# A change to a kernel

A Trainium2 kernel in Tile. Each change is traced through the code before it is run; then its result is given, and at the end why.

## The inputs

From the reference program:

~~~python
D_MODEL = 1024
BATCH = 1
SEQ = 512
DEPTH = 2
N_CONV_LAYERS = DEPTH // 2
N_ATTN_LAYERS = DEPTH - N_CONV_LAYERS
N_HEADS = 8
HEAD_DIM = D_MODEL // (2 * N_HEADS)
V_HEAD_DIM = 2 * HEAD_DIM
CONV_WIDTH = 31
FFN_CONV_WIDTH = 3
D_FF = ((8 * D_MODEL // 3 + 255) // 256) * 256
N_BUCKETS = 32
MAX_DISTANCE = 128
MAX_EXACT = N_BUCKETS // 2
Q_BLOCK = 128
EPS = 1e-6
DEPTH_2 = 1
A_HEADS = 8
A_HEAD_DIM = 64
A_WIDTH = A_HEADS * A_HEAD_DIM
IDX_HEADS = 4
IDX_DIM = 64
TOPK_MAX = 256
B_HEADS = 8
B_NOPE_DIM = 64
B_ROPE_DIM = 32
B_QK_DIM = B_NOPE_DIM + B_ROPE_DIM
B_V_DIM = 64
B_WIDTH = B_HEADS * B_V_DIM
Q_LORA = 256
KV_LORA = 128
ROPE_THETA = 10000.0
REL_BUCKETS = 32
REL_MAX_DIST = 128
N_BRANCHES = 2
D_FF_2 = 4 * D_MODEL
NEG_INF = -1e30
IN_SIZES = (A_WIDTH, A_HEAD_DIM, A_HEAD_DIM, IDX_HEADS * IDX_DIM, IDX_DIM, IDX_HEADS,
            Q_LORA, KV_LORA, B_ROPE_DIM, N_BRANCHES * D_MODEL)
D_IN = sum(IN_SIZES)
_drawn_inputs = setup_inputs
def setup_inputs(seed=0):
    out = dict(first_inputs(seed))
    for name, value in second_inputs(seed + 1).items():
        if name != "x":
            out[name + "_2"] = value
    return out
def setup_inputs(seed=0):
    import zlib
    import numpy as np
    out = dict(_drawn_inputs(seed))
    spreads = {}
    factors = {'cm_b1': 4.041,
     'cm_ln_b': 3.046,
     'lam': 3.021,
     'ffn_dwb': 3.052,
     'attn_norm_g_2': 7.311,
     'b_gate_2': 8.0,
     'q_latent_norm_g_2': 8.0,
     'kv_latent_norm_g_2': 8.0,
     'mlp_norm_g_2': 4.028,
     'final_norm_g_2': 2.769}
    for name, (base, spread) in spreads.items():
        noise = np.random.default_rng([zlib.crc32(name.encode()), seed]).standard_normal(out[name].shape)
        drawn = base * np.exp(spread * noise) if base else spread * noise
        out[name] = __import__('jax').numpy.asarray(drawn.astype(out[name].dtype))
    for name, factor in factors.items():
        out[name] = (out[name] * factor).astype(out[name].dtype)
    return out
~~~

## The kernel

This version passes the check below. Parts that the changes do not touch are left out, as marked.

~~~python
from contextlib import ExitStack
import itertools
import math
import concourse.bass as bass
import concourse.tile as tile
from concourse import mybir
from concourse._compat import with_exitstack
F32 = mybir.dt.float32
F32R = mybir.dt.float32r
BF16 = mybir.dt.bfloat16
I32 = mybir.dt.int32
AF = mybir.ActivationFunctionType
ALU = mybir.AluOpType
AX = mybir.AxisListType
PSUM = bass.MemoryType.PSUM
DRAM = bass.MemoryType.DRAM
S = 512
D = 1024
NT = 4
DFF = 2816
NF = DFF // 128
CW = 31
EPS = 1e-6
NEG = -1e30
SENT = -3.0e38
THR = [0, 1, 2, 3, 4, 5, 6, 7, 8, 9, 10, 11, 12, 13, 14, 15,
       16, 19, 21, 24, 27, 31, 35, 40, 46, 52, 59, 67, 77, 87, 99, 113]
LINIT = 0.8 - 0.6 * math.exp(-0.3 * 1)
PE_TAPS = [7, 3, 3, 7, 11, 19, 19, 22]
POOL_TAPS = [2, 3, 3, 1, 5, 0, 2, 2]
START_PAIRS = 3
START_POOL = False
START_GROUPS = [(0, 1), (1, 1), (2, 2), (4, 2), (6, 2)]
DELAY = 18
CONV_MOD = (2, 3, 5, 7)
FFN_MOD = ()
FFN_RATE = 2
INS = ['x', 'mod_w', 'mod_b', 'norm_g', 'cm_b2', 'lam', 'rel_bias', 'positions_2', 'rel_bias_2', 'final_norm_g_2']
class Pair:
    def __init__(self, his, los):
        self.his, self.los = his, los
    def hi(self, k, a=0, b=S):
        return self.his[k // 2][:, k % 2, a:b]
    def lo(self, k, a=0, b=S):
        return self.los[k // 2][:, k % 2, a:b]
class Builder:
    def __init__(self, ctx, tc, t):
        self.tc, self.nc, self.t = tc, tc.nc, t
        E = ctx.enter_context
        self.gp = E(tc.tile_pool(name="g", bufs=48))
        self.cp = E(tc.tile_pool(name="c", bufs=1))
        self.smp = E(tc.tile_pool(name="sm", bufs=24))
        self.pp = E(tc.tile_pool(name="ps", bufs=8, space=PSUM))
        self.dp = E(tc.tile_pool(name="dr", bufs=1, space=DRAM))
        self.uid = 0
        self.pieces = {}
        self.specs, self.aux, _ = piece_list()
        self.n_dma = self.n_split = self.n_got = 0
        self.la, self.ld = 3, 5
        self.bg = []
        self.late = []
        self.delay = DELAY
        self.bgrate = 0
        self.hi_dve = 0
        self.lo_pool = False
        self.branch = False
    def nm(self, p):
        self.uid += 1
        return f"{p}{self.uid}"
    def G(self, shape, dt=F32, n="g"):
        return self.gp.tile(shape, dt, tag="g", name=self.nm(n))
    def C(self, shape, dt=F32, n="c"):
        return self.cp.tile(shape, dt, tag=self.nm("ct"), name=self.nm(n))
    def SM(self, w, dt=F32, n="sm"):
        return self.smp.tile([128, w], dt, tag="sm", name=self.nm(n))
    def PS(self, shape=None, n="ps", dt=F32):
        return self.pp.tile(shape or [128, 512], dt, tag="ps", name=self.nm(n))
    def wap(self, off, shape):
        k, n = shape[1], shape[2]
        return self.t['w_all'][off:off + 128 * k * n].rearrange("(p k n) -> p k n", p=128, k=k)
    def _dma(self):
        i = self.n_dma
        key, shape, off = self.specs[i]
        raw = self.G(shape, n="wr")
        self.nc.sync.dma_start(out=raw, in_=self.wap(off, shape))
        self.pieces[i] = raw
        self.n_dma += 1
# ... lines 88 to 101 left out
    def ahead(self, n=None):
        while self.n_split < min(self.n_got + (self.la if n is None else n), len(self.specs)):
            self._split()
        while self.n_dma < min(self.n_got + self.ld, len(self.specs)):
            self._dma()
    def get(self, key):
        i = self.n_got
        assert self.specs[i][0] == key, (self.specs[i][0], key)
        self.n_got += 1
        self.ahead()
        self.tick()
        return self.pieces.pop(i)
    def tick(self, n=None):
        for _ in range(self.bgrate if n is None else n):
            if self.late and self.late[0][1] <= 0:
                try:
                    next(self.late[0][2])
                except StopIteration:
                    self.late.pop(0)
            for e in self.late:
                e[1] -= 1
            while self.bg:
                try:
                    next(self.bg[0][1])
                    break
                except StopIteration:
                    self.bg.pop(0)
    def finish(self, tag):
        while any(b[0] == tag for b in self.bg):
            t, g = self.bg.pop(0)
            for _ in g:
                pass
        while any(e[0] == tag for e in self.late):
            for _ in self.late.pop(0)[2]:
                pass
    def col(self, name):
        a, n = COLS[name]
        return self.colt[:, a:a + n]
    def rstd(self, ss, n, w=1):
        sd = self.SM(w)
        self.nc.scalar.activation(out=sd, in_=ss, func=AF.Sqrt, scale=1.0 / n, bias=self.eps)
        r = self.SM(w)
        self.nc.vector.reciprocal(out=r, in_=sd)
        return r
    def mm3(self, ps, lh, ll, rh, rl, start, stop):
        mm = self.nc.tensor.matmul
        mm(ps, lh, rh, start=start, stop=False)
        mm(ps, lh, rl, start=False, stop=False)
        mm(ps, ll, rh, start=False, stop=stop)
    def up_mm(self, ps, w, h, a=0, b=S, nk=8, m=128):
        wh, wl = w
        for k in range(nk):
            self.mm3(ps[:m, a:b], wh[:, k, :m], wl[:, k, :m], h.hi(k, a, b), h.lo(k, a, b), k == 0, k == nk - 1)
    def newpair(self, nk, n="h"):
        return Pair([self.G([128, 2, S], F32R, n=n + "h") for _ in range((nk + 1) // 2)],
                    [self.G([128, 2, S], F32R, n=n + "l") for _ in range((nk + 1) // 2)])
    def mac_pool(self, acc, src, s, first=False):
        nc, n = self.nc, src.shape[-1]
        p = acc if first else self.G([128, n], n="mp")
        nc.gpsimd.tensor_tensor(out=p, in0=src, in1=s.to_broadcast([128, n]), op=ALU.mult)
        if not first:
            nc.gpsimd.tensor_tensor(out=acc, in0=acc, in1=p, op=ALU.add)
    def mod_chunk(self, l, j, kind, g=None, act=None):
        nc, t = self.nc, self.t
        acc = self.G([128, 1024], n="macc")
        raws = []
        def load(k):
            r = self.G([128, 1024], n="mraw")
            nc.sync.dma_start(out=r, in_=t['mod_w'][l, k * 128:(k + 1) * 128, j * 1024:(j + 1) * 1024])
            raws.append(r)
        if kind == 'bc':
            nc.gpsimd.memset(acc, 0.0)
            nc.sync.dma_start(out=acc[0:1, :], in_=t['mod_b'][l:l + 1, j * 1024:(j + 1) * 1024])
        load(0)
        yield
        for k in range(8):
            if k + 1 < 8:
                load(k + 1)
            yield
            first = not k and kind == 'col'
            if k in (FFN_MOD if act is None else act):
                p = acc if first else self.G([128, 1024], n="mp")
                nc.scalar.activation(out=p, in_=raws[k], func=AF.Copy, scale=self.cact[:, k:k + 1])
                if not first:
                    nc.gpsimd.tensor_tensor(out=acc, in0=acc, in1=p, op=ALU.add)
            else:
                self.mac_pool(acc, raws[k], self.cact[:, k:k + 1], first)
            yield
        if kind == 'bc':
            gb = self.G([128, 1024], n="gbc")
            nc.sync.dma_start(out=gb, in_=g.partition_broadcast(128))
        self.late.append([f'm{l}{j}', self.delay, self.mod_end(l, j, kind, g, acc, gb if kind == 'bc' else None)])
    def mod_end(self, l, j, kind, g, acc, gb):
        nc = self.nc
        if kind == 'col':
            ps = self.PS([128, 8])
            for k in range(8):
                nc.tensor.matmul(ps[:, k:k + 1], acc[:, k * 128:(k + 1) * 128], self.ones[:, 0:1], start=True, stop=True)
            yield
            self.mod[l, j] = self.mod_fin(ps, l, j, g, 0, 8)
        else:
            for hf in range(2):
                ps = self.PS()
                nc.tensor.matmul(ps, self.ones, acc[:, hf * 512:hf * 512 + 512], start=True, stop=True)
                yield
                nc.vector.tensor_mul(gb[:, hf * 512:hf * 512 + 512], ps, gb[:, hf * 512:hf * 512 + 512])
            self.mod[l, j] = gb
        yield
    def mod_fin(self, ps, l, j, g, k0, n, o=None):
        nc = self.nc
        if o is None:
            o = self.C([128, 8], n="mcol")
        oo = o[:, k0:k0 + n]
        nc.vector.tensor_add(oo, ps, self.col(('mb', l, j))[:, k0:k0 + n])
        if g is not None:
            nc.vector.scalar_tensor_tensor(out=oo, in0=oo, scalar=1.0, in1=g[:, k0:k0 + n], op0=ALU.add, op1=ALU.mult)
        return o
    def sumsq(self, src, ss, n=1024):
        self.nc.scalar.activation(out=self.junk[:, :n], in_=src, func=AF.Square, accum_out=ss)
    def xr_of(self, tok, spill=True):
        nc = self.nc
        ss = self.SM(1)
        self.sumsq(self.x[tok], ss)
        r = self.rstd(ss, D)
        xr = self.G([128, 1024], n="xr")
        nc.vector.tensor_scalar(out=xr, in0=self.x[tok], scalar1=r, scalar2=None, op0=ALU.mult)
        if spill:
            nc.scalar.dma_start(out=self.xd[tok * 128:tok * 128 + 128, :], in_=self.x[tok])
        self.x[tok] = None
        self.xsrc[tok] = self.xd if spill else self.t['x'][0]
        return xr
    def reload(self):
        for tok in range(NT):
            if self.x[tok] is None:
                self.x[tok] = self.G([128, D], n="x")
                self.nc.scalar.dma_start(out=self.x[tok], in_=self.xsrc[tok][tok * 128:tok * 128 + 128, :])
    def transp(self, src, nb=8):
        out = []
        for q in range((nb + 3) // 4):
            ps = self.PS([128, 4, 128])
            for i in range(min(4, nb - 4 * q)):
                k = 4 * q + i
                self.nc.tensor.transpose(ps[:, i, :], src[:, k * 128:(k + 1) * 128], self.ident)
            out.append(ps)
        return out
    def evac_mod(self, ps, tok, h, A, sh):
        nc = self.nc
        hf = self.G([128, 8, 128], n="hf")
        for k in range(8):
            nc.scalar.activation(out=hf[:, k, :], in_=ps[k // 4][:, k % 4, :], func=AF.Identity,
                                 scale=A[:, k:k + 1], bias=sh[:, k:k + 1])
        self.put(hf, tok, h)
    def put(self, hf, tok, h):
        nc = self.nc
        s = slice(tok * 128, tok * 128 + 128)
        for q in range(4):
            nc.vector.tensor_copy(h.his[q][:, :, s], hf[:, 2 * q:2 * q + 2, :])
            nc.vector.tensor_sub(h.los[q][:, :, s], hf[:, 2 * q:2 * q + 2, :], h.his[q][:, :, s])
    def evac_gain(self, ps, tok, h, g):
        hf = self.G([128, 8, 128], n="hf")
        for k in range(8):
            gk = g[:, k:k + 1] if g.shape[1] > 1 else g[:, 0:1]
            self.nc.scalar.activation(out=hf[:, k, :], in_=ps[k // 4][:, k % 4, :], func=AF.Copy, scale=gk)
        self.put(hf, tok, h)
# ... lines 266 to 278 left out
    def down(self, act, nk, key, half0, chain, T, E, tail=4, bias=None, early=False, tokens=None):
        nc = self.nc
        pk = list(range(0, nk, 2))
        def mm(ps, tok, w, k0, n):
            a, b = tok * 128, tok * 128 + 128
            for i in range(n):
                k = k0 + i
                self.mm3(ps, act.hi(k, a, b), act.lo(k, a, b), w[0][:, i, :], w[1][:, i, :],
                         k == 0 and bias is None, k == nk - 1)
        def begin(ps, half):
            if bias is not None:
                for i, bt in enumerate(bias):
                    nc.tensor.matmul(ps, self.ones1r, bt[:, half * 512:half * 512 + 512], start=i == 0, stop=False)
        if early:
            self.reload()
        ps = [self.PS(n="acc") for _ in range(NT)]
# ... lines 295 to 319 left out
        ps = [self.PS(n="acc") for _ in range(NT)]
# ... lines 321 to 329 left out
        def part(tok, a, b):
            if not head and a == 0:
                begin(ps[tok], 1)
            for w, k0, n in ws[a:b]:
                mm(ps[tok], tok, w, k0, n)
# ... lines 335 to 349 left out
    def down8(self, act, key, chain, T, E, bias=None, pre=None):
# ... lines 351 to 355 left out
        for tok in range(NT):
# ... lines 357 to 361 left out
            for half in range(2):
                p = self.PS(n="acc")
                ps.append(p)
                if half and not tok:
                    ws += [self.get((key, 1, k0)) for k0 in range(0, 8, 2)]
                if bias is not None:
                    for i, bt in enumerate(bias):
                        nc.tensor.matmul(p, self.ones1r, bt[:, half * 512:half * 512 + 512], start=i == 0, stop=False)
                for k in range(8):
                    w = ws[half * 4 + k // 2]
# ... lines 372 to 384 left out
    def start_units(self, units, h, T, E, nA=4, first=2):
        ps = []
        for i in range(nA):
            key, m, post = units[i]
            w = self.get(key)
            p = self.PS(n="up")
            ps.append((w, p, m, post))
            self.up_mm(p, w, h, 0, 256, m=m)
            if i == 0 and first == 2:
# ... lines 394 to 402 left out
    def units(self, units, h):
        for key, m, post in units:
            w = self.get(key)
            p = self.PS(n="up")
            self.up_mm(p, w, h, m=m)
            post(p)
GATE_ORDER = [8, 9, 10, 11, 12, 13, 14, 15, 0, 1, 2, 3, 4, 5, 6, 7]
def piece_list():
    P, lay, aux = [], [], {}
    off = [0]
    def add(key, shape, fn):
        P.append((key, shape, off[0]))
        lay.append(fn)
        off[0] += shape[0] * shape[1] * shape[2]
    def up(key, w, cols, nk=8):
        def fn(i):
            v = w(i).reshape(nk, 128, -1).transpose(1, 0, 2)
            return [v[:, :, c0:c0 + n] for c0, n in cols]
        add(key, [128, nk, sum(n for _, n in cols)], fn)
    def down(key, w, nk):
        for half in range(2):
            for k0 in range(0, nk, 2):
                n = min(2, nk - k0)
                add((key, half, k0), [128, n, 512], lambda i, k0=k0, n=n, half=half: [
                    w(i)[k0 * 128:(k0 + n) * 128, half * 512:half * 512 + 512].reshape(n, 128, 512).transpose(1, 0, 2)])
    W = START_PAIRS * 128
# ... lines 429 to 435 left out
    def ffn(l):
        for j in range(NF):
            up(('fi', l, 'g', j), lambda i: i['ffn_w_in'][l], [(j * 128, 128)])
            up(('fi', l, 'v', j), lambda i: i['ffn_w_in'][l], [(DFF + j * 128, 128)])
        down(('fo', l), lambda i: i['ffn_w_out'][l], NF)
# ... lines 441 to 447 left out
    def wi(i):
        return i['w_in_2'][0]
# ... lines 450 to 456 left out
    def uq(i, a, e):
        return [i['w_uq_2'][0].reshape(2, 128, 8, 96)[:, :, :, a:e].transpose(1, 0, 2, 3).reshape(128, 2, 8 * (e - a))]
# ... lines 459 to 478 left out
    for k0, nk in START_GROUPS:
        for c in (1, 0):
            for r in range(nk):
                up(('m0', c, k0, r), lambda i, r=r, nk=nk: i['mod_w'][0, r * 512:r * 512 + 1024 // nk],
                   [(c * 1024 + k0 * 128, nk * 128)], nk=8 // nk)
    for key, shape, o in P[n:]:
        aux[key] = (o, shape)
    return P[:n], aux, lay
COL_VECS = [('c', 8, lambda i: i['c'][0]), ('n00', 8, lambda i: i['norm_g'][0, 0]),
# ... lines 488 to 490 left out
            ('taps', 8 * CW, lambda i: i['cm_dw'][0].reshape(-1)),
            ('n02', 8, lambda i: i['norm_g'][0, 2]), ('n10', 8, lambda i: i['norm_g'][1, 0]),
            ('n12', 8, lambda i: i['norm_g'][1, 2]), ('kvg', 8, lambda i: i['kv_norm_g']),
            (('mb', 0, 4), 8, lambda i: i['mod_b'][0, 4096:5120]), (('mb', 0, 3), 8, lambda i: i['mod_b'][0, 3072:4096]),
# ... lines 495 to 501 left out
COLS, NCOL = {}, 0
# ... lines 503 to 506 left out
def layout(inputs):
    import numpy as np
    P, aux, lay = piece_list()
    parts = []
    for fn in lay:
        v = fn(inputs)
        parts.append(np.ascontiguousarray(v[0] if len(v) == 1 else np.concatenate(v, axis=-1)).reshape(-1))
    d = {n: np.ascontiguousarray(inputs[n]) for n in INS}
    d['w_all'] = np.concatenate(parts)
    d['cols'] = np.ascontiguousarray(np.concatenate([f(inputs).reshape(n, 128).T for _, n, f in COL_VECS], axis=1))
    d.update(_consts())
    return d
# ... lines 519 to 521 left out
def tile_model(ctx, tc, t, out, stop=None):
    b = Builder(ctx, tc, t)
    with tc.manual_schedule():
        try:
            program(b, t, out, stop)
        except Stop:
            pass
def program(b, t, out, stop):
    nc = b.nc
    ng = t['norm_g']
    def dump():
        b.reload()
        for tok in range(NT):
            nc.sync.dma_start(out=out[0, tok * 128:tok * 128 + 128, :], in_=b.x[tok])
        raise Stop
    b.ident = b.C([128, 128], n="ident")
    b.colt = b.C([128, NCOL], n="cols")
    nc.sync.dma_start(out=b.colt[:, 0:NCOL0], in_=t['cols'][:, 0:NCOL0])
    nc.sync.dma_start(out=b.ident, in_=t['k_ident'])
    b.ones = b.C([128, 128], n="ones")
    nc.vector.memset(b.ones, 1.0)
# ... lines 543 to 547 left out
    b.xd = b.dp.tile([S, D], F32, name="xd")
    b.mod = {}
    b.cact = b.C([128, 8], n="cact")
    nc.scalar.activation(out=b.cact, in_=b.col('c'), func=AF.Silu)
    h = b.newpair(8)
    A0, sh0 = b.C([128, 8], n="mcol"), b.C([128, 8], n="mcol")
    raws, accs, group = {}, {}, {}
    for k0, nk in START_GROUPS:
        for i in range(nk):
            group[k0 + i] = (k0, nk)
    def m_load(k0, nk):
        for c in (1, 0):
            for r in range(nk):
                off, shape = b.aux['m0', c, k0, r]
                raws[c, k0, r] = b.G(shape, n="mraw")
                nc.sync.dma_start(out=raws[c, k0, r], in_=b.wap(off, shape))
    def m_acc(k0, nk):
        ac = accs[k0] = b.G([128, 2, nk * 128], n="macc")
        for k in range(8):
            for c in (1, 0):
                w = raws[c, k0, k // (8 // nk)][:, k % (8 // nk), :]
                if not c and START_POOL:
                    b.mac_pool(ac[:, 0, :], w, b.cact[:, k:k + 1], not k)
                elif not k:
                    nc.vector.tensor_scalar(out=ac[:, c, :], in0=w, scalar1=b.cact[:, 0:1], scalar2=None, op0=ALU.mult)
                else:
                    nc.vector.scalar_tensor_tensor(out=ac[:, c, :], in0=w, scalar=b.cact[:, k:k + 1], in1=ac[:, c, :],
                                                   op0=ALU.mult, op1=ALU.add)
            yield
    def m_fin(k0, nk):
        ps = b.PS([128, 2, nk])
        for c in (1, 0):
            for i in range(nk):
                nc.tensor.matmul(ps[:, c, i:i + 1], accs[k0][:, c, i * 128:i * 128 + 128], b.ones[:, 0:1],
                                 start=True, stop=True)
        b.mod_fin(ps[:, 1, :], 0, 1, b.col('n00'), k0, nk, A0)
        b.mod_fin(ps[:, 0, :], 0, 0, None, k0, nk, sh0)
    def h_t(k):
        ps = b.PS([128, 4, 128])
        for tok in range(NT):
            nc.tensor.transpose(ps[:, tok, :], xrs[tok][:, k * 128:k * 128 + 128], b.ident)
        return ps
    def h_evac(k, ps):
        p = ps.rearrange("p a c -> p (a c)")
        hf = b.G([128, 512], n="hf")
        nc.scalar.activation(out=h.hi(k), in_=p, func=AF.Identity, scale=A0[:, k:k + 1], bias=sh0[:, k:k + 1])
        nc.scalar.activation(out=hf, in_=p, func=AF.Identity, scale=A0[:, k:k + 1], bias=sh0[:, k:k + 1])
        nc.vector.tensor_sub(h.lo(k), hf, h.hi(k))
    cb1, cdwb, lng, lnb = b.col('b1'), b.col('dwb'), b.col('lng'), b.col('lnb')
    taps = b.col('taps')
    taph, tapl = b.C([128, 8 * CW], F32R, n="taph"), b.C([128, 8 * CW], F32R, n="tapl")
    dg = {}
    def diags(js):
        for j in js:
            dg[j] = []
            for k in range(PE_TAPS[j]):
                if k % 8 == 0:
                    dg[j].append((b.G([128, 8, 128], F32R, n="dh"), b.G([128, 8, 128], F32R, n="dl")))
                for tt, d in zip((taph, tapl), dg[j][k // 8]):
                    nc.scalar.activation(out=d[:, k % 8, :], in_=b.ident, func=AF.Copy,
                                         scale=tt[:, k * 8 + j:k * 8 + j + 1].bitcast(F32))
                if k % 2:
                    yield
            yield
# ... lines 612 to 615 left out
    for tok in range(NT):
        nc.sync.dma_start(out=b.x[tok], in_=t['x'][0, tok * 128:tok * 128 + 128, :])
    for _ in m_acc(*START_GROUPS[0]):
        pass
# ... lines 620 to 624 left out
    b._dma()
    nc.sync.dma_start(out=b.colt[:, NCOL0:], in_=t['cols'][:, NCOL0:])
    b.ahead(1)
    ex = diags([0, 1, 2, 3])
# ... lines 629 to 631 left out
    def steps(n):
        for _ in range(n):
            next(gemv, None)
    steps(8)
    b.ahead(2)
    acc = [b.PS(n="up") for _ in range(2 * START_PAIRS)]
    for k in range(8):
# ... lines 639 to 647 left out
        def mms(i0, i1):
            for i in range(i0, i1):
                b.mm3(acc[i], wh[:, 0, i * 128:i * 128 + 128], wl[:, 0, i * 128:i * 128 + 128], h.hi(k), h.lo(k),
                      k == 0, k == 7)
# ... lines 652 to 662 left out
        else:
            next(ex, None)
            next(ex, None)
        mms(n // 2, n)
    b.la, b.ld, b.lo_pool = 3, 5, False
    b2 = []
    brow = b.G([1, 1024], n="b2")
    nc.sync.dma_start(out=brow, in_=t['cm_b2'][0:1])
    for i in range(2):
        b2.append(b.G([1, 1024], F32R, n="b2s"))
    nc.vector.tensor_copy(b2[0], brow)
    nc.vector.tensor_sub(b2[1], brow, b2[0])
    z = [b.G([128, 2, S], n="z") for _ in range(4)]
    u, zp, pz = {}, {}, {}
    def glu(j, pa, pg):
        sg = b.G([128, 512], n="sg")
        nc.scalar.activation(out=sg, in_=pg, func=AF.Sigmoid, bias=cb1[:, 8 + j:9 + j])
        uf, uh, ul = b.G([128, CW - 1 + S], n="u"), b.G([128, CW - 1 + S], F32R, n="uh"), b.G([128, CW - 1 + S], F32R, n="ul")
        nc.vector.memset(uf[:, 0:CW - 1], 0.0)
        nc.vector.scalar_tensor_tensor(out=uf[:, CW - 1:], in0=pa, scalar=cb1[:, j:j + 1], in1=sg,
                                       op0=ALU.add, op1=ALU.mult)
        nc.scalar.copy(uh, uf)
        nc.vector.tensor_sub(ul, uf, uh)
        u[j] = (uf, uh, ul)
    def conv_pe(j):
        n = PE_TAPS[j]
        uf, uh, ul = u[j]
        zp[j] = b.PS(n="zp")
        for k in range(n):
            dh, dl = dg[j][k // 8]
            b.mm3(zp[j], dh[:, k % 8, :], dl[:, k % 8, :], uh[:, k:k + S], ul[:, k:k + S], k == 0, k == n - 1)
        dg.pop(j)
        k = CW - 1
        pz[j] = b.G([128, 512], n="pz")
        nc.scalar.activation(out=pz[j], in_=uf[:, k:k + S], func=AF.Identity, scale=taps[:, k * 8 + j:k * 8 + j + 1],
                             bias=cdwb[:, j:j + 1])
        k = CW - 2 - POOL_TAPS[j]
        nc.scalar.activation(out=z[j // 2][:, j % 2, :], in_=uf[:, k:k + S], func=AF.Copy, scale=taps[:, k * 8 + j:k * 8 + j + 1])
        for k in range(CW - 1 - POOL_TAPS[j], CW - 1):
            b.mac_pool(pz[j], uf[:, k:k + S], taps[:, k * 8 + j:k * 8 + j + 1])
    def conv_dve(j):
        uf = u[j][0]
        zz = z[j // 2][:, j % 2, :]
        pend = [zz, zp[j]]
        ks = list(range(PE_TAPS[j], CW - 2 - POOL_TAPS[j]))
        for i, k in enumerate(ks):
            a = pend[i % 2]
            nc.vector.scalar_tensor_tensor(out=a, in0=uf[:, k:k + S], scalar=taps[:, k * 8 + j:k * 8 + j + 1], in1=a,
                                           op0=ALU.mult, op1=ALU.add)
        nc.vector.tensor_add(zz, zz, zp.pop(j))
        nc.vector.tensor_add(zz, zz, pz.pop(j))
        u.pop(j)
    dgen = diags([4, 5, 6, 7])
    rb = rel_biases(b, t)
    b.bg = [(k, b.mod_chunk(*a, act=CONV_MOD)) for k, a in [
        ('m02', (0, 2, 'bc', ng[0, 1])), ('m04', (0, 4, 'col', b.col('n02'))), ('m03', (0, 3, 'col'))]]
    glu(0, acc[0], acc[START_PAIRS])
    for j in range(8):
        b.tick(3)
        next(rb, None)
        if START_PAIRS + j < 8:
            q = START_PAIRS + j
            pa, pg = b.PS(n="up"), b.PS(n="up")
            b.up_mm(pa, b.get(('w1', 'a', q)), h)
            if j == 0:
                for i in range(1, START_PAIRS):
                    glu(i, acc[i], acc[START_PAIRS + i])
                del acc
                for _ in ex:
                    pass
                conv_pe(0)
            b.up_mm(pg, b.get(('w1', 'g', q)), h)
        next(rb, None)
        for _ in range(6):
            next(dgen, None)
        b.tick(3)
        if j < 7:
            conv_pe(j + 1)
        conv_dve(j)
        b.tick(3)
        if START_PAIRS + j < 8:
            glu(q, pa, pg)
    b.lo_pool = True
    b.ahead(4)
    b.lo_pool = False
    b.branch = True
    for _ in rb:
        pass
    a_ = b.newpair(8)
    mv = b.C([128, NT, 2], n="mv")
    lsd, lrs, lnbias = b.SM(4), b.SM(4), b.SM(4)
    pst = {}
    for tok in range(NT):
        s = slice(tok * 128, tok * 128 + 128)
        pst[tok] = []
        st = b.SM(12)
        for q in range(2):
            p = b.PS([128, 4, 128])
            for i in range(4):
                k = 4 * q + i
                nc.tensor.transpose(p[:, i, :], z[k // 2][:, k % 2, s], b.ident)
            pst[tok].append(p)
            nc.vector.bn_stats(out=st[:, q * 6:q * 6 + 6], in_=p.rearrange("p a c -> p (a c)"))
        nc.vector.bn_aggr(out=mv[:, tok, :], in_=st.rearrange("p (a c) -> p a c", c=6))
        nc.scalar.activation(out=lsd[:, tok:tok + 1], in_=mv[:, tok, 1:2], func=AF.Sqrt, bias=b.eps)
    nc.vector.reciprocal(out=lrs, in_=lsd)
    zn = {}
    def ln_norm(tok):
        zn[tok] = b.G([128, 1024], n="zn")
        for q in range(2):
            nc.vector.tensor_scalar(out=zn[tok][:, q * 512:q * 512 + 512], in0=pst[tok][q].rearrange("p a c -> p (a c)"),
                                    scalar1=mv[:, tok, 0:1], scalar2=lrs[:, tok:tok + 1], op0=ALU.subtract, op1=ALU.mult)
        pst.pop(tok)
    def ln_put(tok):
        pb = b.transp(zn.pop(tok))
        hf = b.G([128, 8, 128], n="hf")
        for k in range(8):
            nc.scalar.activation(out=hf[:, k, :], in_=pb[k // 4][:, k % 4, :], func=AF.Silu,
                                 scale=lng[:, k:k + 1], bias=lnb[:, k:k + 1])
        b.put(hf, tok, a_)
    def ln_tok(tok):
        if tok == 0:
            ln_norm(0)
            ln_norm(1)
            ln_put(0)
            ln_norm(2)
            ln_put(1)
            ln_norm(3)
        elif tok < 3:
            ln_put(tok + 1)
        return True
    if stop == 'conf_in':
        dump()
    sk1, bias2 = b.rb
    y0 = {}
    def half0(tok, ps):
        if tok % 2 == 0:
            y0[-1] = b.G([128, 2, 512], n="y0")
        y0[tok] = y0[-1][:, tok % 2, :]
        nc.scalar.copy(y0[tok], ps)
    xr, tp = {}, {}
    def mk_chain(gb):
        def chain(tok, ps):
            b.post_norm(tok, y0.pop(tok), ps, gb())
            xr[tok] = b.xr_of(tok)
        return chain
    def chain8(gb):
        def chain(tok, ps0, ps1):
            b.post_norm(tok, ps0, ps1, gb())
            xr[tok] = b.xr_of(tok)
        return chain
    def T(tok):
        tp[tok] = b.transp(xr.pop(tok))
    def T_keep(tok):
        tp[tok] = b.transp(xr[tok])
    def ffn(l, fin):
        dw, dwb = b.col(('dw', l)), b.col(('dwb', l))
        inter = Pair([], [])
        pend = {}
        def conv3(ps, j):
            if j < NF:
                pend[-1] = b.G([128, 2, 512], n="fc")
            o = pend[-1][:, j // NF, :]
            nc.scalar.activation(out=o, in_=ps, func=AF.Identity, scale=dw[:, 88 + j:89 + j], bias=dwb[:, j:j + 1])
            nc.vector.scalar_tensor_tensor(out=o[:, 1:], in0=ps[:, :S - 1], scalar=dw[:, 44 + j:45 + j], in1=o[:, 1:],
                                           op0=ALU.mult, op1=ALU.add)
            nc.vector.scalar_tensor_tensor(out=o[:, 2:], in0=ps[:, :S - 2], scalar=dw[:, j:j + 1], in1=o[:, 2:],
                                           op0=ALU.mult, op1=ALU.add)
            return o
        def post_g(j):
            def f(ps):
                o = conv3(ps, j)
                nc.scalar.activation(out=o, in_=o, func=AF.Silu)
                pend[j] = o
            return f
        def post_v(j):
            def f(ps):
                o = conv3(ps, NF + j)
                g = pend.pop(j)
                nc.vector.tensor_mul(o, o, g)
                if j % 2 == 0:
                    inter.his.append(b.G([128, 2, S], F32R, n="ih"))
                    inter.los.append(b.G([128, 2, S], F32R, n="il"))
                nc.scalar.copy(inter.hi(j), o)
                nc.vector.tensor_sub(inter.lo(j), o, inter.hi(j))
            return f
        units = []
        for j in range(NF):
            units.append((('fi', l, 'g', j), 128, post_g(j)))
            units.append((('fi', l, 'v', j), 128, post_v(j)))
        return units, inter
    def run_ffn(l, E, h, bg, rate, chain, T2, E2):
        units, inter = ffn(l, None)
        b.bg += bg
        b.bgrate = rate
        b.start_units(units, h, T, E, first=3)
        b.down(inter, NF, ('fo', l), half0, chain, T2, E2)
    b.finish('m02')
    b.bgrate = FFN_RATE
    h = b.newpair(8)
    def E_mod(h, l, ja, js):
        def E(tok):
            if tok == 0:
                b.finish(f'm{l}{ja}')
                b.finish(f'm{l}{js}')
            b.evac_mod(tp.pop(tok), tok, h, b.mod[l, ja], b.mod[l, js])
        return E
    E = E_mod(h, 0, 4, 3)
    b.reload()
    for _ in b.down8(a_, 'w2', chain8(lambda: b.mod[0, 2]), T, E, bias=b2, pre=ln_tok):
        pass
    if stop == 'conf':
        dump()
    def lam_gen():
        lamt = b.G([128, 256], n="lamt")
        nc.sync.dma_start(out=lamt, in_=t['lam'][0].rearrange("a d -> (a d)").partition_broadcast(128))
        yield
        yield
# ... lines 881 to 890 left out
        yield
    mods = [('lam', lam_gen()), ('m05', b.mod_chunk(0, 5, 'bc', ng[0, 3])), ('m12', b.mod_chunk(1, 2, 'bc', ng[1, 1])),
            ('m11', b.mod_chunk(1, 1, 'col', b.col('n10'))), ('m10', b.mod_chunk(1, 0, 'col')),
            ('m14', b.mod_chunk(1, 4, 'col', b.col('n12'))), ('m13', b.mod_chunk(1, 3, 'col')),
            ('m15', b.mod_chunk(1, 5, 'bc', ng[1, 3]))]
    holder = {}
    def E_kv(tok):
        if tok == 0:
            holder['kv'] = b.newpair(8)
        b.evac_gain(tp.pop(tok), tok, holder['kv'], b.col('kvg'))
    run_ffn(0, E, h, mods, FFN_RATE, mk_chain(lambda: b.mod[0, 5]), T_keep, E_kv)
    if stop == 'ffn0':
        dump()
# ... lines 904 to 912 left out
        for tok in range(NT):
# ... lines 914 to 931 left out
    for q in range(2):
        bts = b.G([128, 4, 256], n="bt")
        a0 = sk1[4 * q:4 * q + 1, 0, 127:128]
        nc.sync.dma_start(out=bts, in_=bass.AP(a0.tensor, a0.offset, [[383, 128], [128 * 384, 4], [1, 256]]))
        for i in range(4):
            bt[4 * q + i] = bts[:, i, :]
# ... lines 938 to 952 left out
    def attn1_s(hd, qb):
# ... lines 954 to 956 left out
        for c in range(2):
            p = b.PS(n="sc")
            nc.tensor.matmul(p[:, :n], qt[hd][c * 64:c * 64 + 64, qb * 128:qb * 128 + 128],
                             kt[hd][c * 64:c * 64 + 64, :n], start=True, stop=True)
            sc.append(p)
        m = b.SM(4)
        nm = b.SM(2)
# ... lines 964 to 991 left out
    def attn1_t(hd, qb, pt):
        p = b.PS([128, 4, 128], n="aT")
        for kb in range(qb + 1):
            nc.tensor.transpose(p[:, kb, :], pt[:, 0, kb * 128:kb * 128 + 128], b.ident)
        at = b.G([128, 4, 128], n="at")
        nc.scalar.copy(at[:, :qb + 1, :], p[:, :qb + 1, :])
        return at
    def attn1_v(hd, qb, at, ri):
        p = b.PS([128, 128], n="pv")
        for kb in range(qb + 1):
            nc.tensor.matmul(p, at[:, kb, :], v[kb][:, hd * 128:hd * 128 + 128], start=kb == 0, stop=kb == qb)
        oo = o[qb][:, hd * 128:hd * 128 + 128]
        nc.scalar.activation(out=oo, in_=p, func=AF.Copy, scale=ri[:, 0:1])
        nc.scalar.activation(out=b.junk[:, 0:128], in_=p, func=AF.Square, scale=ri[:, 0:1], accum_out=oss[qb][:, hd:hd + 1])
# ... lines 1006 to 1021 left out
    for _ in proj(0):
# ... lines 1023 to 1025 left out
    sg = b.C([128, 1], n="sg")
    nc.vector.tensor_scalar(out=sg, in0=b.col('subln'), scalar1=1.0 - LINIT, scalar2=None, op0=ALU.mult)
    age = {}
    h = b.newpair(8)
    E = E_mod(h, 1, 4, 3)
    def done(j):
        hd, tok = todo[j]
        if hd < 7:
            return
        if tok == 0:
            holder['oc'] = b.newpair(8)
            b.reload()
            fillers.append(b.down8(holder['oc'], 'wo', chain8(lambda: b.mod[1, 2]), T, E, pre=lambda tok: age.get(tok, 0) >= 12))
        r = b.rstd(oss[tok], 128, w=8)
        nc.vector.tensor_tensor(out=o[tok].rearrange("p (h e) -> p h e", e=128),
# ... lines 1041 to 1043 left out
    def advance():
        for tok in age:
            age[tok] += 1
            if age[tok] == 6:
                b.evac_gain(b.transp(o[tok]), tok, holder['oc'], sg)
        while fillers:
            try:
                next(fillers[0])
                return
            except StopIteration:
                fillers.pop(0)
    fillers = [proj(hd) for hd in range(1, 8)]
    def fill(i, part):
        n = (112 * (2 * i + part + 1)) // 52 - (112 * (2 * i + part)) // 52 if i < 26 else 4
        for _ in range(n):
            advance()
# ... lines 1060 to 1062 left out
    if stop == 'attn':
        dump()
    ang2, mlg, bgt, qlg, kvl = [b.col(n) for n in ('ang', 'mlg', 'bgt', 'qlg', 'kvl')]
    def E_b2(tok):
        if tok == 0:
            holder['h2'] = b.newpair(8)
        b.evac_gain(tp.pop(tok), tok, holder['h2'], ang2)
# ... lines 1070 to 1073 left out
def second(b, t, out, stop, T, tp, xr, holder, E_b2, bias2, pipeline, bgt, qlg, kvl, mlg, dump, half0):
# ... lines 1075 to 1080 left out
    SWAP = [(j + 16) % 32 for j in range(32)]
    def G2(n):
        g = b.G([128, 2, 512], n=n)
        return [g[:, 0, :], g[:, 1, :]]
# ... lines 1085 to 1090 left out
    def p_ikak(ps):
        nc.scalar.copy(ikt[0:64, :], ps[0:64, :])
        nc.vector.tensor_copy(ikt[64:128, :], ps[0:64, :])
        nc.scalar.copy(akt[0:64, :], ps[64:128, :])
        nc.vector.tensor_copy(akt[64:128, :], ps[64:128, :])
    def p_mix(ps):
        nc.scalar.copy(mix[0:100, :], ps[0:100, :])
        sw = b.G([128, 512], n="sw")
        nc.vector.stream_shuffle(sw[64:96, :], mix[64:96, :], SWAP)
        nc.vector.tensor_mul(krope[64:96, :], mix[64:96, :], cos_t[64:96, :])
        nc.vector.tensor_mul(sw[64:96, :], sw[64:96, :], sin_t[64:96, :])
        nc.vector.tensor_add(krope[64:96, :], krope[64:96, :], sw[64:96, :])
    def cp(dst, scale=1.0):
        def f(ps):
            nc.scalar.activation(out=dst, in_=ps, func=AF.Copy, scale=scale)
        return f
# ... lines 1107 to 1111 left out
    def latent(src, g, n, dst):
# ... lines 1113 to 1119 left out
        R = b.G([128, 512], n="R")
# ... lines 1121 to 1141 left out
    ps = b.PS([128, NT, 128])
    for tok in range(NT):
# ... lines 1144 to 1156 left out
        for tok in range(NT):
# ... lines 1158 to 1163 left out
    def qn_up():
        wh, wl = b.get('uqn')
        for j in range(4):
            p = b.PS(n="uq")
            for k in range(2):
                b.mm3(p, wh[:, k, j * 128:j * 128 + 128], wl[:, k, j * 128:j * 128 + 128], cn.hi(k), cn.lo(k), k == 0, k == 1)
            nc.scalar.copy(qh[j][0:64, 0, :], p[0:64, :])
            nc.vector.tensor_copy(qh[j][0:64, 1, :], p[64:128, :])
            yield
# ... lines 1173 to 1188 left out
    def unit_gen(key, act, post, nk=8):
        w = b.get(key)
        p = b.PS(n="unit")
        for k in range(nk):
            b.mm3(p, w[0][:, k, :], w[1][:, k, :], act.hi(k), act.lo(k), k == 0, k == nk - 1)
            if k < nk - 1:
                yield
        post(p)
        yield
    def alternate(x, y, n):
        for _ in x:
            for _ in range(n):
                next(y, None)
        for _ in y:
            pass
# ... lines 1204 to 1244 left out
    SCB = 96 ** -0.5
# ... lines 1246 to 1290 left out
    def att_t(hd, qb, pt2):
        p = b.PS([128, 4, 128], n="aT")
        for kb in range(qb + 1):
            nc.tensor.transpose(p[:, kb, :], pt2[:, 0, kb * 128:kb * 128 + 128], b.ident)
        at = pt2[:, 1, :].rearrange("p (a c) -> p a c", c=128)
        nc.vector.tensor_copy(at[:, :qb + 1, :], p[:, :qb + 1, :])
        return at
    def mk_v(val, od):
        def f(hd, qb, at, ri):
            p = b.PS([128, 64], n="pv")
            for kb in range(qb + 1):
                nc.tensor.matmul(p, at[:, kb, :], val(kb, hd), start=kb == 0, stop=kb == qb)
            nc.scalar.activation(out=od[qb][:, hd * 64:hd * 64 + 64], in_=p, func=AF.Copy, scale=ri)
        return f
    hb = b.C([128, 16], n="hb")
    nc.vector.tensor_scalar(out=hb, in0=bgt, scalar1=0.5, scalar2=None, op0=ALU.mult)
    def gate(j):
        def f(ps):
            if j % 2 == 0:
                gates[j // 2] = b.G([128, 2, 512], n="gate")
            nc.scalar.activation(out=gates[j // 2][:, j % 2, :], in_=ps, func=AF.Tanh, scale=0.5, bias=hb[:, j:j + 1])
        return f
    def branch_b(j):
        def f(ps):
            g = gates[4 + j // 2][:, j % 2, :]
            nc.vector.scalar_tensor_tensor(out=g, in0=g, scalar=1.0, in1=ps, op0=ALU.add, op1=ALU.mult)
        return f
# ... lines 1318 to 1323 left out
    def cmaj(tok, src, dst):
        ps = b.transp(src[tok], 4)[0]
        a = slice(tok * 128, tok * 128 + 128)
        hf = b.G([128, 4, 128], n="hf")
        nc.scalar.copy(hf, ps)
        for q in range(2):
            nc.vector.tensor_copy(dst.his[q][:, :, a], hf[:, 2 * q:2 * q + 2, :])
            nc.vector.tensor_sub(dst.los[q][:, :, a], hf[:, 2 * q:2 * q + 2, :], dst.his[q][:, :, a])
    def advance():
        for kt in age:
            age[kt] += 1
            if age[kt] == 3:
                cmaj(kt[1], ob if kt[0] == 'm' else oa, yb if kt[0] == 'm' else ya[0])
        while fillers:
            try:
                next(fillers[0])
                return
            except StopIteration:
                fillers.pop(0)
    def s_of(kind, hd, qb):
        if kind == 'd' and not oa:
            oa.extend(G2("oa") + G2("oa"))
        if kind == 'd' and qb and qb not in msk:
            while qb not in msk:
                b.tick(1)
        return (mla_s if kind == 'm' else dsa_s)(hd, qb)
    def v_of(kind, hd, qb, at, ri):
        vals[kind](hd, qb, at, ri)
    def done(j):
        kind, hd, qb = todo[j]
        if hd == 7:
            if kind == 'd' and not ya:
                ya.append(b.newpair(4, n="ya"))
            age[kind, qb] = 0
    plan = [3.4] * 32 + [1.6] * 40
    owed = [0.0]
    def fill(i, part):
        owed[0] += plan[i] / 2
        while owed[0] >= 1:
            owed[0] -= 1
            advance()
        b.tick(1)
# ... lines 1366 to 1378 left out
    def half_add(tok, ps):
        nc.vector.tensor_add(b.x[tok][:, 0:512], b.x[tok][:, 0:512], ps)
    def chain3(tok, ps0, ps1):
        half_add(tok, ps0)
        nc.vector.tensor_add(b.x[tok][:, 512:], b.x[tok][:, 512:], ps1)
        xr[tok] = b.xr_of(tok)
    def E3(tok):
        if tok == 0:
            holder['h3'] = b.newpair(8)
        b.evac_gain(tp.pop(tok), tok, holder['h3'], mlg)
    b.reload()
    for _ in b.down8(mg, 'wout', chain3, T, E3):
# ... lines 1391 to 1397 left out
        def mk(j):
            def f(ps):
                r = b.G([128, 512], n="r")
                nc.scalar.activation(out=r, in_=ps, func=AF.Relu)
                nc.vector.scalar_tensor_tensor(out=r, in0=ps, scalar=0.0, in1=r, op0=ALU.max, op1=ALU.mult)
                if j % 2 == 0:
                    inter.his.append(b.G([128, 2, S], F32R, n="ih"))
                    inter.los.append(b.G([128, 2, S], F32R, n="il"))
                nc.scalar.copy(inter.hi(j), r)
                nc.vector.tensor_sub(inter.lo(j), r, inter.hi(j))
            return f
        return [(('f1', q * 16 + j), 128, mk(j)) for j in range(16)]
    def none(*a):
        pass
    def add1(tok, ps):
        nc.vector.tensor_add(b.x[tok][:, 512:], b.x[tok][:, 512:], ps)
    def final(tok, ps):
        add1(tok, ps)
        ss = b.SM(1)
        b.sumsq(b.x[tok], ss)
        r = b.rstd(ss, D)
        y = b.G([128, 1024], n="y")
        nc.vector.scalar_tensor_tensor(out=y, in0=b.x[tok], scalar=r, in1=fg, op0=ALU.mult, op1=ALU.mult)
        nc.sync.dma_start(out=out[0, tok * 128:tok * 128 + 128, :], in_=y)
# ... lines 1422 to 1427 left out
def rope_tables(b, t):
# ... lines 1429 to 1440 left out
    MAGIC = 12582912.0
# ... lines 1442 to 1464 left out
def rel_biases(b, t):
# ... lines 1466 to 1490 left out
    ps = b.PS()
# ... lines 1492 to 1495 left out
    fd1 = b.dp.tile([8, 384], F32, name="fd1")
    nc.sync.dma_start(out=fd1, in_=f1)
    yield
    sk1 = b.dp.tile([8, 128, 384], F32, name="sk1")
# ... lines 1500 to 1503 left out
    ps = b.PS()
# ... lines 1505 to 1508 left out
    fd2 = b.dp.tile([8, 1024], F32, name="fd2")
    nc.sync.dma_start(out=fd2, in_=f2)
    yield
    sk2 = b.dp.tile([8, 128, 640], F32, name="sk2")
    nc.sync.dma_start(out=sk2, in_=fd2[:, 0:640].unsqueeze(1).to_broadcast([8, 128, 640]))
    yield
    bias2 = b.dp.tile([8, S, S], F32, name="bias2")
# ... lines 1516 to 1535 left out
        ps = b.PS([128, 1])
# ... lines 1537 to 1557 left out
def _consts():
    import numpy as np
    d = np.arange(511, -1, -1)
    bucket = np.searchsorted(np.array(THR), d, side='right') - 1
    oh2 = (bucket[None, :] == np.arange(32)[:, None]).astype(np.float32)
    oh1 = oh2[:, 256:].copy()
    oh1[31] -= 1.0
    invf = np.float32(10000.0) ** (-np.arange(0, 32, 2, dtype=np.float32) / np.float32(32))
    p = np.arange(128)
    rope = np.stack([invf[p % 16], np.where(p % 32 < 16, -1.0, 1.0)], 1).astype(np.float32)
    return {'k_ident': np.eye(128, dtype=np.float32), 'k_onehot': np.concatenate([oh1, oh2], 1),
            'k_rope': np.ascontiguousarray(rope)}
def build(nc, arrays, stop=None):
    t = {}
    for name, a in arrays.items():
        t[name] = nc.dram_tensor(f"in_{name}_dram", a.shape, mybir.dt.from_np(a.dtype), kind="ExternalInput").ap()
    out = nc.dram_tensor("out_0_dram", (1, 512, 1024), F32, kind="ExternalOutput").ap()
    with tile.TileContext(nc) as tc:
        tile_model(tc, t, out, stop)
def kernel(**inputs):
    import numpy as np
    import concourse.bacc as bacc
    from concourse.bass_utils import run_bass_kernel_spmd
    nc = bacc.Bacc("TRN2", target_bir_lowering=False, num_devices=1)
    arrays = layout(inputs)
    build(nc, arrays)
    r = run_bass_kernel_spmd(nc, [{f"in_{n}_dram": a for n, a in arrays.items()}], core_ids=[0])
    return r.results[0]["out_0_dram"]
~~~

## The check

Each version is built for the chip and then run in the instruction-level simulator with its race detector on. The run must end, and the outputs must be finite and agree with the reference within bounds. A version can fail by a data race, a semaphore race, a deadlock, NaN or inf, wrong values, a read of memory that it has not written, or a refusal by the build. The simulator fills memory that was never written with NaN and refuses most reads of bytes that still belong to an earlier tile. Tile gives a tile its slot at its first write; tiles of one tag take their slots in the order in which the code first writes them, while other ready work may be reordered; a deadlock over slots is found when the kernel is built. The race detector takes semaphore waits and drains, with what follows from them, as order. Queue order serves between TensorE's matmuls and transposes, except in the row-tile case below; on another engine it does not order a compute instruction's write after an earlier compute instruction's read, whatever the distance. It also counts as data races, when nothing orders them, two engines on one PSUM bank and 32-partition quadrant, reads included; two matmuls from different row tiles of one tiling mode into one bank and quadrant; and two Pool instructions in which different Q7 cores both read or both write the same 16 partitions, the cores being counted from each operand's start partition. A wait on an engine's compute instruction covers its earlier compute instructions. Most reads of SBUF or PSUM bytes last written under another tensor's name are refused, padding included.

## Change 1, to the kernel above

~~~diff
--- before.py
+++ after.py
@@ -27,7 +27,7 @@
        16, 19, 21, 24, 27, 31, 35, 40, 46, 52, 59, 67, 77, 87, 99, 113]
 LINIT = 0.8 - 0.6 * math.exp(-0.3 * 1)
 PE_TAPS = [7, 3, 3, 7, 11, 19, 19, 22]
-POOL_TAPS = [2, 3, 3, 1, 5, 0, 2, 2]
+POOL_TAPS = [3, 4, 4, 2, 6, 2, 3, 3]
 START_PAIRS = 3
 START_POOL = False
 START_GROUPS = [(0, 1), (1, 1), (2, 2), (4, 2), (6, 2)]
@@ -35,6 +35,7 @@
 CONV_MOD = (2, 3, 5, 7)
 FFN_MOD = ()
 FFN_RATE = 2
+PM = (6, 3, 1, 0, 1, 0, 1, 0, 0)
 INS = ['x', 'mod_w', 'mod_b', 'norm_g', 'cm_b2', 'lam', 'rel_bias', 'positions_2', 'rel_bias_2', 'final_norm_g_2']
 class Pair:
     def __init__(self, his, los):
@@ -191,6 +192,20 @@
             gb = self.G([128, 1024], n="gbc")
             nc.sync.dma_start(out=gb, in_=g.partition_broadcast(128))
         self.late.append([f'm{l}{j}', self.delay, self.mod_end(l, j, kind, g, acc, gb if kind == 'bc' else None)])
+    def mod_pe(self, l, j, g=None):
+        nc = self.nc
+        raws = []
+        for k in range(8):
+            raws.append(self.G([128, 1024], n="mraw"))
+            nc.sync.dma_start(out=raws[k], in_=self.t['mod_w'][l, k * 128:(k + 1) * 128, j * 1024:(j + 1) * 1024])
+        yield
+        ps = self.PS([128, 8])
+        for i in range(8):
+            for k in range(8):
+                nc.tensor.matmul(ps[:, i:i + 1], raws[k][:, i * 128:i * 128 + 128], self.cact[:, k:k + 1],
+                                 start=k == 0, stop=k == 7)
+            yield
+        self.mod[l, j] = self.mod_fin(ps, l, j, g, 0, 8)
     def mod_end(self, l, j, kind, g, acc, gb):
         nc = self.nc
         if kind == 'col':
@@ -715,7 +730,7 @@
     dgen = diags([4, 5, 6, 7])
     rb = rel_biases(b, t)
     b.bg = [(k, b.mod_chunk(*a, act=CONV_MOD)) for k, a in [
-        ('m02', (0, 2, 'bc', ng[0, 1])), ('m04', (0, 4, 'col', b.col('n02'))), ('m03', (0, 3, 'col'))]]
+        ('m02', (0, 2, 'bc', ng[0, 1])), ('m04', (0, 4, 'col', b.col('n02')))]]
     glu(0, acc[0], acc[START_PAIRS])
     for j in range(8):
         b.tick(3)
@@ -748,6 +763,11 @@
     b.branch = True
     for _ in rb:
         pass
+    pm = b.mod_pe(0, 3)
+    def pmod(n):
+        for _ in range(n):
+            next(pm, None)
+    pmod(1 + PM[0])
     a_ = b.newpair(8)
     mv = b.C([128, NT, 2], n="mv")
     lsd, lrs, lnbias = b.SM(4), b.SM(4), b.SM(4)
@@ -762,6 +782,7 @@
                 k = 4 * q + i
                 nc.tensor.transpose(p[:, i, :], z[k // 2][:, k % 2, s], b.ident)
             pst[tok].append(p)
+            pmod(PM[1 + 2 * tok + q])
             nc.vector.bn_stats(out=st[:, q * 6:q * 6 + 6], in_=p.rearrange("p a c -> p (a c)"))
         nc.vector.bn_aggr(out=mv[:, tok, :], in_=st.rearrange("p (a c) -> p a c", c=6))
         nc.scalar.activation(out=lsd[:, tok:tok + 1], in_=mv[:, tok, 1:2], func=AF.Sqrt, bias=b.eps)
~~~

### Trace

1. The diff, in order.
 - `POOL_TAPS` grows from `[2,3,3,1,5,0,2,2]` to `[3,4,4,2,6,2,3,3]`. It moves boundaries in `conv_pe` and `conv_dve`, tag "g" tiles `mp`, and columns of `taps`.
 - `PM`, nine integers, is new.
 - `mod_pe` is new: eight tag "g" tiles `[128,1024]`, one tag "ps" tile `[128,8]`, 64 matmuls, then `mod_fin`.
 - `m03` leaves `b.bg`, so its `mod_chunk` and its `mod_end` go.
 - `pm = b.mod_pe(0, 3)`, `pmod`, and `pmod(1 + PM[0])` are placed before `a_`.
 - `pmod(PM[1 + 2 * tok + q])` is placed in the layernorm transpose loop.

2. Does every tap of the 31 still occur exactly once? PE covers 0..PE-1. DVE covers `range(PE_TAPS[j], CW - 2 - POOL_TAPS[j])`. ScalarE takes `CW - 2 - POOL_TAPS[j]`. Pool takes `range(CW - 1 - POOL_TAPS[j], CW - 1)`, and ScalarE takes 30 with the bias.
 - j=0: PE 0..6, DVE 7..25, ACT 26, Pool 27..29, ACT 30.
 - j=4: PE 0..10, DVE 11..22, ACT 23, Pool 24..29, ACT 30.
 - j=5: PE 0..18, DVE 19..26, ACT 27, Pool 28..29, ACT 30.
 - j=7: PE 0..21, DVE 22..25, ACT 26, Pool 27..29, ACT 30.
 No tap is missing or doubled, and no DVE range is empty. Slices reach at most 29+512 = 541 of 542 columns.

3. Does the extra Pool work bring a new access? `mac_pool` writes `p`, a fresh tag "g" tile, then adds it into `acc`, which is `pz[j]`. Both instructions start at partition 0 on all 128 partitions, so each Q7 core stays on its own 16. The first write of `pz[j]` is the ScalarE `Identity`, and the last reader is the DVE `tensor_add(zz, zz, pz.pop(j))`. These are tile accesses that Tile orders. For j=5 Pool goes from zero taps to two, and `pz[5]` was already written by ScalarE before them. Each `mp` has its last read in the next Pool instruction, so the demand for slots at one time does not rise with the count.

4. `mod_pe` trips. `pmod(1 + PM[0])` makes 7 calls: call 1 issues the loads, and calls 2..7 do i=0..5. At tok=0, q=0, `PM[1]` = 3: calls 8 and 9 do i=6 and i=7, and call 10 runs `mod_fin` and ends the generator. Later entries 1,0,1,0,1,0,0 hit `next(pm, None)` on an exhausted generator. The last index is 1+6+1 = 8, inside nine entries. So `b.mod[0,3]` is set during tok 0.

5. Is the value right? `raws[k][p, i*128+m]` is `mod_w[0, k*128+p, 3072+i*128+m]`. `cols` is built by `reshape(n, 128).T`, so `cact[p,k]` is silu(c[k*128+p]). The matmul contracts p and sums over k, giving `ps[m,i]`, the same layout the old `mod_end` column path gave. `mod_fin` adds `self.col(('mb', 0, 3))`, which is in `COL_VECS` as `mod_b[0, 3072:4096]`, with `g` None as the removed entry had. The source slice 3072:4096 is the chunk that the old `mod_chunk(0, 3, 'col')` loaded. The values match up to rounding.

6. Does accumulation in one bank lose anything? Per column i the eight matmuls run together, with `start=k == 0` first. The next column's start clears the written bits of the whole 2 KiB bank. The Trainium skill's PSUM page says that only bits are cleared and data stay. At i=3, columns 0..2 are complete and nothing adds to them again. Column 3's k=1..7 find the bit set by its own k=0. No other group shares the bank: the interleaved transposes use `p`, another tag "ps" tile, and no two live tiles share a bank. Column 7's last matmul precedes `mod_fin`, whose DVE read is dependent on it. This closes.

7. Operands: `raws[k][:, i*128:i*128+128]` and `cact[:, k:k+1]` are both F32 in SBUF, K=128, M=128, N=1. The output is an fp32 PSUM column at a 4-byte offset. `cact` was written by the Silu activation at the start. The raw bytes are written in full by the DMA under the tile's own name. `mod_fin` gives DVE only one PSUM tensor input, and `b.col` is SBUF.

8. PSUM slots: do eight pst tiles plus the new `ps` exceed 8? `pst` holds two per token until `ln_norm`, which runs only in `ln_tok` inside `down8`: 8 tiles in total. The new `ps` is first written before `p` of (0,0), and its last access, `mod_fin`, comes in code before the transposes of (0,1). At most 2 are live at (0,0), and 8 at (3,1), whose slot can be the one `ps` freed. `mod_fin` waits only for matmuls already issued and for earlier DVE work, none of which waits for (3,1). No cycle. A generator still open there would have made 9, but step 4 closes it at (0,0).

9. With m03 removed, is some late entry left to allocate PSUM after pst is full? There are 8 × 3 `tick(3)` calls, 72 ticks.
 - `m02` yields 17 times and ends at tick 18; `m04` starts in the same tick and ends at 35.
 - The late `m02` (delay 18) reaches 0 after tick 36, runs at 37..39 and pops at 40.
 - `m04`'s delay runs out at tick 53; it runs at 54 and 55 and pops at 56.
 Both finish before 72, so `finish('m02')` and E_mod's `finish('m04')` do nothing. With `bg` empty, `while self.bg` simply falls through. `finish('m03')` finds no tag, and the lookup `b.mod[l, js]` happens inside `E(tok)`, after step 4.

10. SBUF tag "g": 48 slots. At the eight raws the printed holders are `z` 4, `b2` 2, the `m02` result 1, and pieces `ahead(4)` with `ld` 5. `_split` is left out; at two tiles a piece that is about 9. With 8 raws this is about 24. `h`, `dg` and `u` have their last readers earlier in code. `a_` (8), `x` (4), `zn` and `hf` come after the raws' last reader. The raw DMAs wait for earlier readers, and these do not depend on later PE work. No deadlock shows. `rel_biases` is left out, but `for _ in rb` drains it first. The constant pool gains nothing: `mod_fin` allocated its `mcol` before too.

11. Neighbours. On PE, the mod matmuls stand after conv and before the transposes of (0,1), all full 128-row tiles, so no row-tile clash. On DVE, `mod_fin` precedes `bn_stats` of (0,0), which reads another bank. On sync, eight loads follow the piece loads and read only the input `mod_w`. The removed `m03` took its Pool adds and its waits with it; nothing else used its `acc`.

12. Weighing. The riskiest new access is the PSUM `ps` among the eight held `pst` banks, closed by `PM[1]` = 3 ending the generator before the second transpose tile. The shared-bank column groups close by their sequential order. Remaining doubt lies in left-out lines and in rounding shifts that reach later selection. The forecast is that the version passes.

Verdict before the run: it passes the check (chance of passing: 90 in 100).

### Result

The version passed the check.

## Why change 1 passed

A near version deadlocked:

~~~text
DeadlockException: Deadlock detected!
Tile ps389_3327 (needed by I-3328, InstMatmult from kernel.py::783) is waiting for a slot of tag 'ps' of pool 'ps' (bufs=8); all of that tag's slots are held by ps364_3254, ps379_3276, ps380_3282, ps382_3291, ps383_3297, ps385_3306, ps386_3312, ps388_3321.
If the tiles on a line above must be live at the same time, raise bufs= for their tag or give some of them another tag.
  line 1605, in kernel: build(nc, arrays)
  line 1597, in build: with tile.TileContext(nc) as tc:
~~~

From that version to this one:

~~~diff
--- before.py
+++ after.py
@@ -36,5 +36,5 @@
 FFN_MOD = ()
 FFN_RATE = 2
-PM = (1, 0)
+PM = (6, 3, 1, 0, 1, 0, 1, 0, 0)
 INS = ['x', 'mod_w', 'mod_b', 'norm_g', 'cm_b2', 'lam', 'rel_bias', 'positions_2', 'rel_bias_2', 'final_norm_g_2']
 class Pair:
@@ -783,5 +783,5 @@
                 nc.tensor.transpose(p[:, i, :], z[k // 2][:, k % 2, s], b.ident)
             pst[tok].append(p)
-            pmod(PM[1])
+            pmod(PM[1 + 2 * tok + q])
             nc.vector.bn_stats(out=st[:, q * 6:q * 6 + 6], in_=p.rearrange("p a c -> p (a c)"))
         nc.vector.bn_aggr(out=mv[:, tok, :], in_=st.rearrange("p (a c) -> p a c", c=6))
@@ -806,5 +806,4 @@
             ln_norm(0)
             ln_norm(1)
-            pmod(9)
             ln_put(0)
             ln_norm(2)
~~~

Eight `pst` tiles stay live until `ln_norm`, and the "ps" pool has 8 slots. The accumulator of `mod_pe` uses the same tag, so it must be finished before the last transpose tile. Here `pmod(1 + PM[0])` makes seven calls (loads, then columns 0 to 5). `PM[1]` = 3, used at tok 0, q 0, does columns 6 and 7 and then `mod_fin`. The slot is therefore free before the later transposes, and (3,1) is the eighth live tile.

The near version had `PM = (1, 0)`. It made two calls, so column 0 was written and the tile took a slot. `pmod(PM[1])` then did nothing, and `pmod(9)` stood after `ln_norm(0)` and `ln_norm(1)`, past all eight transpose tiles.

The message lists eight holders and one waiter. Counting names from the new accumulator gives 8 for `a_`, 2 for `mv`, 3 for `lsd`, `lrs`, `lnbias`, and 1 for `st`. That makes ps364 likely the accumulator and ps379 the first `pst` tile. ps389 is then the tile of tok 3, q 1, waiting on a slot that only later code would release.

The rule on slots and first-write order comes from the check's statement and the message. That each column's start clears bits and not data, so finished columns stay, is the Trainium skill's PSUM page.

On a chip. No chip run of this version is shown, and a pass in the simulator leaves that open.

The trace in hindsight. Step 8 decided it, resting on step 4's call count: 2 live at (0,0), 8 at (3,1), and "A generator still open there would have made 9", which the near run bears out. Step 2 is false in one place: "Slices reach at most 29+512 = 541 of 542 columns". Tap 30 in `conv_pe` reads `uf[:, 30:542]`, so the reach is 542, exactly the width, still in bounds. Step 9's ticks (18, 35, 37 to 40, 54 to 56, of 72) recount correctly. Step 10's "about 9" for the weight pieces rested on the left-out `_split`. The pass settles that no slot deadlock arises there, and that the rounding shift of step 12 stays within the bounds.

To carry over. When, under `tc.manual_schedule()`, a generator that holds a PSUM tile is interleaved with a loop that keeps many tiles of the same tag, count its calls and confirm that its last access to the tile comes, in code order, before the loop's first write that would need one slot more than `bufs`.
